# A change to a kernel

A Trainium2 kernel in raw Bass. Each change is traced through the code before it is run; then its result is given, and at the end why.

## The inputs

From the reference program:

~~~python
D_MODEL = 1024
BATCH = 1
SEQ = 2048
DEPTH = 1
N_MIXERS = 4
BLOCK = 128
EPS = 1e-6
SB_HEADS = 16
SB_HEAD_DIM = D_MODEL // SB_HEADS
SB_WIDTH = SB_HEADS * SB_HEAD_DIM
GM_WIDTH = 2 * D_MODEL
GM_CHUNK = 128
GM_GROUPS = 16
CV_WIDTH = 2 * D_MODEL
CV_KERNEL = 31
FX_HEADS = 16
FX_HEAD_DIM = D_MODEL // FX_HEADS
FX_WIDTH = FX_HEADS * FX_HEAD_DIM
kernel_name = "hybrid_sb_gmlp_conv_fox_trunk"
_drawn_inputs = setup_inputs
def setup_inputs(seed: int = 0) -> dict:
    key = jax.random.key(seed)
    ks = iter(jax.random.split(key, 32))
    nA, nB, nC, nD = _layer_counts()
    f32 = jnp.float32
    def nrm(shape, scale):
        return jax.random.normal(next(ks), shape, f32) * scale
    def gain(n, width):
        return 1.0 + nrm((n, width), 0.02)
    d_in = D_MODEL ** -0.5
    return {
        "x": nrm((BATCH, SEQ, D_MODEL), 1.0),
        "a_norm": gain(nA, D_MODEL),
        "a_w_in": nrm((nA, D_MODEL, 4 * SB_WIDTH), d_in),
        "a_w_out": nrm((nA, SB_WIDTH, D_MODEL), SB_WIDTH ** -0.5),
        "b_norm": gain(nB, D_MODEL),
        "b_w_in": nrm((nB, D_MODEL, 3 * GM_WIDTH), d_in),
        "b_v_ln_g": gain(nB, GM_WIDTH),
        "b_v_ln_b": nrm((nB, GM_WIDTH), 0.02),
        "b_w_s": nrm((nB, GM_GROUPS, GM_CHUNK, GM_CHUNK), GM_CHUNK ** -0.5),
        "b_b_s": 1.0 + nrm((nB, GM_GROUPS, GM_CHUNK), 0.1),
        "b_w_out": nrm((nB, GM_WIDTH, D_MODEL), GM_WIDTH ** -0.5),
        "c_norm": gain(nC, D_MODEL),
        "c_w_in": nrm((nC, D_MODEL, 3 * CV_WIDTH), d_in),
        "c_conv_w": nrm((nC, CV_KERNEL, CV_WIDTH), CV_KERNEL ** -0.5),
        "c_conv_b": nrm((nC, CV_WIDTH), 0.02),
        "c_ln_g": gain(nC, CV_WIDTH),
        "c_ln_b": nrm((nC, CV_WIDTH), 0.02),
        "c_w_out": nrm((nC, CV_WIDTH, D_MODEL), CV_WIDTH ** -0.5),
        "d_norm": gain(nD, D_MODEL),
        "d_w_in": nrm((nD, D_MODEL, 4 * FX_WIDTH + FX_HEADS), d_in),
        "d_b_f": 3.0 + nrm((nD, FX_HEADS), 0.5),
        "d_w_out": nrm((nD, FX_WIDTH, D_MODEL), FX_WIDTH ** -0.5),
        "final_norm": 1.0 + nrm((D_MODEL,), 0.02),
    }
def setup_inputs(seed=0):
    import zlib
    import numpy as np
    out = dict(_drawn_inputs(seed))
    spreads = {}
    factors = {'a_norm': 4.658, 'final_norm': 2.825}
    for name, (base, spread) in spreads.items():
        noise = np.random.default_rng([zlib.crc32(name.encode()), seed]).standard_normal(out[name].shape)
        drawn = base * np.exp(spread * noise) if base else spread * noise
        out[name] = __import__('jax').numpy.asarray(drawn.astype(out[name].dtype))
    for name, factor in factors.items():
        out[name] = (out[name] * factor).astype(out[name].dtype)
    return out
~~~

## The kernel

This version passes the check below. Parts that the changes do not touch are left out, as marked.

~~~python
import concourse.bass as bass
from concourse import mybir
from contextlib import ExitStack
F32 = mybir.dt.float32
F32R = mybir.dt.float32r
BF16 = mybir.dt.bfloat16
ALU = mybir.AluOpType
ACT = mybir.ActivationFunctionType
P = 128
S = 2048
D = 1024
H = 16
DH = D // H
KT = D // P
NB = S // P
CH = 512
NC = S // CH
CB = CH // P
EPS = 1e-6
Z_SCALE = DH ** -0.5
HD = D // 2
HH = H // 2
GB = 2
GT = GB * P
SCRATCH = 1024
KB = 1024
AT_IDENT = SCRATCH + 128
AT_HT_HI = AT_IDENT + 512
AT_HT_LO = AT_HT_HI + 64 * KB
BASE = AT_HT_LO + 64 * KB
AT_W = [(BASE + 8 * KB * b, BASE + 8 * KB * b + 4 * KB) for b in range(2)]
AT_Y = BASE + 16 * KB
AT_X = BASE + 24 * KB
AT_U = BASE + 32 * KB
AT_RT = BASE + 56 * KB
AT_DV = BASE + 68 * KB
AT_OST = BASE + 80 * KB
AT_A = BASE + 84 * KB
AT_B = BASE + 86 * KB
AT_MASK = BASE + 88 * KB
AT_VT = BASE + 90 * KB
AT_SMALL = AT_VT + 512
AT_WV = [(BASE, BASE + 16 * KB), (BASE + 32 * KB, BASE + 48 * KB)]
AT_XT = [BASE + 64 * KB, BASE + 68 * KB, BASE + 72 * KB]
AT_XROW = [BASE + 76 * KB, BASE + 84 * KB]
AT_VST = AT_OST
AT_JUNK = BASE + 92 * KB
AT_VFIRST = AT_U + 16 * KB
AT_PAIR = BASE + 76 * KB
AT_WO_HI = AT_HT_HI
AT_WO_LO = AT_HT_LO
AT_SLOT = [(AT_HT_HI + 32 * KB, AT_HT_HI + 40 * KB, AT_HT_LO + 32 * KB),
           (AT_HT_HI + 48 * KB, AT_HT_HI + 56 * KB, AT_HT_LO + 48 * KB)]
AT_SLOT += [(BASE + at * KB, BASE + (at + 8) * KB, BASE + (at + 16) * KB) for at in (0, 24, 48)]
AT_XAGAIN = [AT_HT_LO + 40 * KB, AT_HT_LO + 44 * KB, BASE + 72 * KB, BASE + 76 * KB]
AT_NORM_ROW = AT_HT_LO + 56 * KB
AT_JUNK2 = AT_HT_LO + 60 * KB
AT_STAT2 = AT_HT_LO + 62 * KB
def place(nc, name, shape, dt, offset):
    return nc.alloc_sbuf_tensor_at(name, shape, dt, offset=offset)
def as_f32(ap):
    return ap.bitcast(F32)
QPM = 3 * KT
LAST_G = KT - 2
def column_tiles():
    tiles = []
    for i in range(KT):
        tiles += [("k", i), ("q", i)]
        if i >= 2:
            tiles.append(("g", i - 2))
    return tiles + [("g", i) for i in range(LAST_G, KT)]
def projection_groups():
    number = {tile: n for n, tile in enumerate(TILES)}
    order = []
    for i in range(KT):
        k, q = number["k", i], number["q", i]
        order += [(k, 0), (q, 0), (k, 1)] if i == 0 else [(k, 0), (k, 1), (q, 0)]
        order += [(k, 2), (k, 3), (q, 1), (q, 2), (q, 3)]
        if i >= 2:
            order += [(number["g", i - 2], c) for c in range(NC)]
    first, last = number["g", LAST_G], number["g", KT - 1]
    return order + [(first, 0), (first, 1), (last, 0), (last, 1), (first, 2), (last, 2), (first, 3), (last, 3)]
TILES = column_tiles()
GROUPS = projection_groups()
NT = len(TILES)
NG = len(GROUPS)
GROUP_OF = {(TILES[t][0], TILES[t][1], c): g for g, (t, c) in enumerate(GROUPS)}
FIRST_G = [min(g for g, (t, _) in enumerate(GROUPS) if t == n) for n in range(NT)]
FINAL_G = [max(g for g, (t, _) in enumerate(GROUPS) if t == n) for n in range(NT)]
def stores_through(g):
    return sum(16 if TILES[t][0] == "g" else 32 for t, _ in GROUPS[:g + 1])
GATES_STORED = stores_through(NG - 1)
def column_tile_index(tile):
    kind, pair = tile
    return {"q": 0, "k": KT, "g": 2 * KT}[kind] + pair
STEPS = [(h, c, j, r) for h in range(H) for c in range(NC) for j in range(c, NC) for r in range(CB)]
HS = len(STEPS) // H
NS = len(STEPS)
LEAD_SCORES = 9
LEAD_TURN = 2
LEAD_SCAN = 6
RU, RZ, RT, RO, RP = 3, 2, 3, 2, 2
TURN_AFTER = 4
BEFORE = 4
LEAD_FILL = 6
FILL_NUM, FILL_DEN = 697, 200
def filled(n):
    made = BEFORE * QPM + LEAD_FILL * min(n + 1 + LEAD_SCORES, LEAD_SCORES)
    return min(made + max(n + 1, 0) * FILL_NUM // FILL_DEN, NG * QPM)
def done_step(g):
    n = -LEAD_SCORES - 1
    while filled(n) < (g + 1) * QPM:
        n += 1
    return n
DONE = [done_step(g) for g in range(NG)]
LOAD_W = {DONE[FINAL_G[t - 2]] + 1: t for t in range(2, NT)}
HI_W = {n + 5: t for n, t in LOAD_W.items()}
LO_W = {n + 7: t for n, t in LOAD_W.items()}
GROUPS_DONE = {n: [g for g in range(BEFORE, NG) if DONE[g] == n] for n in range(-LEAD_SCORES, NS + 8)}
WO_FROM = DONE[GROUP_OF["g", KT - 1, 1]] + 1
def each_head(offsets):
    return {max(HS * h + at, -LEAD_SCORES): (h, j) for h in range(H) for j, at in enumerate(offsets) if h or j > 1}
PAIR_LOAD = each_head((-17, -14, -10, -3))
PAIR_DIF = each_head((-14, -11, -7, 0))
PAIR_HI = each_head((-12, -9, -5, 2))
PAIR_LO = each_head((-10, -7, -3, 4))
TG = S // GT
OUTM = GB * 2 * QPM
RG = len(AT_SLOT)
RX = len(AT_XAGAIN)
SHORT_FROM = DONE[GROUP_OF["g", KT - 1, 2]] + 1
REST_FROM = max(DONE[NG - 1] + 1, NS - HS + 4 * CB + 3)
PIECE = 2
PIECES = KT // PIECE
PIECE_STEP = [SHORT_FROM + 5, SHORT_FROM + 7, SHORT_FROM + 9, REST_FROM + 2] + [REST_FROM + 5 + 2 * i for i in range(PIECES)]
SUM_AT = {n: i for i, n in enumerate(PIECE_STEP)}
GATE_AT = {n + 2: i for i, n in enumerate(PIECE_STEP)}
LOW_AT = {n + 4: i for i, n in enumerate(PIECE_STEP)}
OUT_FROM = REST_FROM + 5
OUT_FILL = 6
def out_filled(n):
    return min(max(n + 1 - OUT_FROM, 0) * OUT_FILL, OUTM)
def score_cols(m):
    _, c, j, r = STEPS[m]
    return r * P if j == c else 0
def sigma_block(m):
    _, c, j, r = STEPS[m]
    return CB - 1 - r if j == c else r
def turn_width(m):
    _, c, j, _ = STEPS[m]
    return (sigma_block(m) + 1) * P if j == c else CH
def chunk_end(m):
    h, c, j, r = STEPS[m]
    return NC * h + c if j == NC - 1 and r == CB - 1 else None
def inside(m):
    return 0 <= m < NS
CHAIN = 5
def rms_chain(nc, dve, chain, count, mean_sq, root, recip, tmp):
    def link(ins):
        nonlocal count
        ins.then_inc(chain, 1)
        count = count + 1
        dve.wait_ge(chain, count)
    link(nc.vector.reciprocal(recip, root))
    link(nc.vector.tensor_tensor(tmp, recip, recip, ALU.mult))
    link(nc.vector.tensor_tensor(tmp, tmp, mean_sq, ALU.mult))
    link(nc.vector.tensor_scalar(tmp, tmp, -0.5, 1.5, ALU.mult, ALU.add))
    link(nc.vector.tensor_tensor(recip, recip, tmp, ALU.mult))
    return count
def all_stages(nc, x, xT, a_norm, w_v, w_qkg, w_out, v_dram, qk_hi, qk_lo, g_dram, o_hi, o_lo,
                         final_norm, out):
    with ExitStack() as ctx:
        def sem(name):
            return ctx.enter_context(nc.semaphore(name))
        def sems(name, count):
            return [sem(f"{name}{n}") for n in range(count)]
        ident = place(nc, "ident", [P, P], F32, AT_IDENT)
# ... lines 178 to 204 left out
        rt_lo = [place(nc, f"r_turned_lo{n}", [P, CH], F32R, AT_RT + 4 * KB * n + 2 * KB) for n in range(RT)]
        o_st = [place(nc, f"o_stage{n}", [P, CH], F32, AT_OST + 2 * KB * n) for n in range(RO)]
        unbroken = place(nc, "unbroken", [P, CH], F32, AT_MASK)
        vT = place(nc, "v_first_T", [P, KT, NB], F32, AT_VT)
        wo_hi = place(nc, "wo_hi", [P, KT, D], F32R, AT_WO_HI)
        wo_lo = place(nc, "wo_lo", [P, KT, D], F32R, AT_WO_LO)
        wo_raw = place(nc, "w_out_raw", [P, KT, D], F32, AT_WO_LO)
        oa = [place(nc, f"o_part_hi{n}", [P, KT, GT], F32, at[0]) for n, at in enumerate(AT_SLOT)]
        ob = [place(nc, f"o_part_lo{n}", [P, KT, GT], F32, at[1]) for n, at in enumerate(AT_SLOT)]
        gt = [place(nc, f"gate{n}", [P, KT, GT], F32, at[2]) for n, at in enumerate(AT_SLOT)]
        m_hi = [place(nc, f"gated_hi{n}", [P, KT, GT], F32R, at[1]) for n, at in enumerate(AT_SLOT)]
        m_lo = [place(nc, f"gated_lo{n}", [P, KT, GT], F32R, at[2]) for n, at in enumerate(AT_SLOT)]
        xy = [place(nc, f"x_again{n}", [P, D], F32, at) for n, at in enumerate(AT_XAGAIN)]
# ... lines 218 to 221 left out
        def pb(name):
            return ctx.enter_context(nc.psum_tensor(name, [P, CH], F32))
# ... lines 224 to 262 left out
        s_plo = sem("made_lo_ready")
# ... lines 264 to 269 left out
        s_t = sem("turned")
        s_hi = sem("r_hi_ready")
        s_lo = sem("r_lo_ready")
        s_dvused = sem("dv_chunk_used")
        s_o = sem("o_ready")
        s_ost = sem("o_evacuated")
        s_woraw = sems("w_out_raw_loaded", KT)
        s_wohi = sem("w_out_hi_ready")
        s_wolo = sem("w_out_lo_ready")
        s_oout = sems("o_stored", RO)
        s_gst = sem("made_stored")
        s_in = sems("group_loaded", RG)
        s_first = sem("first_group_last_k_loaded")
        s_psum = sem("piece_summed")
        s_pstart = sem("piece_started")
        s_pgated = sem("piece_gated")
# ... lines 286 to 304 left out
        def block_of(s):
            return s // CB, slice((s % CB) * P, (s % CB + 1) * P)
        def piece_ks(i):
            k = i % PIECES * PIECE
            return slice(k, k + PIECE)
        def y_banks(n):
            return y_ps[max(n - 1, 0) % len(y_ps)]
        def quarter(q):
            return slice(2 * q, 2 * q + 2)
        def v_stored(eng, v):
            eng.wait_ge(s_vout[v % 2], sum(32 if n % NB else 16 for n in range(v % 2, v + 1, 2)))
        def dv_free(eng, h, j):
            if h and j < NC - 1:
                eng.wait_ge(s_dvused, (NC - 1) * (h - 1) + j + 1)
            if h and j == NC - 1:
                eng.wait_ge(s_o, NC * h)
        with nc.Block() as block:
            @block.sync
            def _(sp):
                def load_x(s):
                    if s >= 2:
                        sp.wait_ge(s_sumsq, s - 1)
                    sp.dma_start(xrow[s % 2][:], x[s * P:(s + 1) * P, :]).then_inc(s_x[s % 2], 16)
                def load_xT(n):
                    if n >= 3:
                        sp.wait_ge(s_hlo, n - 2)
                    sp.dma_start(xt[n % 3][:], xT[n % NB]).then_inc(s_xT[n % 3], 16)
                def load_wv(f, q):
                    sp.dma_start(wv_raw[f][:, quarter(q), :], w_v[f, :, quarter(q), :]).then_inc(s_wvraw[f][q], 16)
                def load_pair(h, j):
                    d = NC * h + j
                    if d >= 2:
                        sp.wait_ge(s_dlo, d - 1)
                    blocks = slice(j * CB, (j + 1) * CB)
                    sp.dma_start(va[d % 2][:], v_dram[h, 0:P, blocks, :]).then_inc(s_va[d % 2], 16)
                    sp.dma_start(vb[d % 2][:], v_dram[h, 1:P + 1, blocks, :]).then_inc(s_va[d % 2], 16)
                def load_w(t):
                    if t >= 2:
                        sp.wait_ge(s_p, FINAL_G[t - 2] + 1)
                    sp.dma_start(w_raw[t % 2][:], w_qkg[column_tile_index(TILES[t])]).then_inc(s_wraw[t % 2], 16)
                def load_k(h, j):
                    sp.wait_ge(s_gst, stores_through(GROUP_OF["k", h // 2, j]))
                    if h:
                        sp.wait_ge(s_z, STEPS.index((h - 1, j, j, CB - 1)) + 1)
                    rows, cols = slice(D + h * DH, D + (h + 1) * DH), slice(j * CH, (j + 1) * CH)
                    sp.dma_start(as_f32(k_parts[0:DH, cols]), qk_hi[rows, cols]).then_inc(s_k[j], 16)
                    sp.dma_start(as_f32(k_parts[DH:P, cols]), qk_lo[rows, cols]).then_inc(s_k[j], 16)
                def load_q(h, c):
                    sp.wait_ge(s_gst, stores_through(GROUP_OF["q", h // 2, c]))
                    before = (h, c - 2) if c >= 2 else (h - 1, c + 2)
                    if before[0] >= 0:
                        sp.wait_ge(s_z, STEPS.index((*before, NC - 1, CB - 1)) + 1)
                    rows, cols = slice(h * DH, (h + 1) * DH), slice(c * CH, (c + 1) * CH)
                    for tile, top, bottom in ((q_parts, qk_hi, qk_lo), (q_swapped, qk_lo, qk_hi)):
                        sp.dma_start(as_f32(tile[c % 2][0:DH, :]), top[rows, cols]).then_inc(s_q[c % 2], 16)
                        sp.dma_start(as_f32(tile[c % 2][DH:P, :]), bottom[rows, cols]).then_inc(s_q[c % 2], 16)
                def chunk_stored(c):
                    sp.wait_ge(s_oout[c % RO], 32 * ((NC * (H - 1) + c) // RO + 1))
                def load_group(t, k, loaded):
                    rows, cols = slice(k.start * P, k.stop * P), slice(t * GT, (t + 1) * GT)
                    for tile, src in ((oa, o_hi), (ob, o_lo), (gt, g_dram)):
                        sp.dma_start(tile[t % RG][:, k, :], src[rows, cols].rearrange("(k p) t -> p k t", p=P)).then_inc(loaded, 16)
                def load_xy(b):
                    if b >= RX:
                        sp.wait_ge(s_stored[b % RX], 16 * (b // RX))
                    sp.dma_start(xy[b % RX][:], x[b * P:(b + 1) * P, :]).then_inc(s_xy[b % RX], 16)
                sp.dma_start(norm_col[:], a_norm).then_inc(s_norm, 16)
                load_wv(0, 0)
                load_xT(0)
                sp.wait_ge(s_wvraw[0][0], 16)
                load_xT(1)
                load_wv(0, 1)
                load_wv(0, 2)
                load_x(0)
# ... lines 379 to 387 left out
                sp.wait_ge(s_zero, 1)
                sp.dma_start(v_dram[:, P, NB - 1, :], zeros[:]).then_inc(s_zrow, 16)
                for s in range(NB):
                    load_xT(NB + s)
                    if s == 3:
                        sp.wait_ge(s_v, NB)
                        load_w(0)
                        load_w(1)
                sp.wait_ge(s_v, 2 * NB)
                for v in range(2 * NB - 2, 2 * NB):
                    v_stored(sp, v)
                sp.wait_ge(s_zrow, 16)
                sp.dma_start(v_first[:].rearrange("t (h n) -> t h n", h=H),
                             v_dram[:, 0, :, :].rearrange("h t n -> t h n")).then_inc(s_vfirst, 16)
                load_pair(0, 0)
                load_pair(0, 1)
# ... lines 404 to 407 left out
                for n in range(-LEAD_SCORES, NS):
# ... lines 409 to 427 left out
                            load_k(h, 3)
                            load_q(h, 1)
                        if at == 12:
                            load_q(h, 2)
                        if at == 19:
                            load_q(h, 3)
                    if WO_FROM <= n < WO_FROM + KT:
                        k = n - WO_FROM
                        if k == 0:
                            sp.wait_ge(s_p, GROUP_OF["g", KT - 1, 1] + 1)
                        sp.dma_start(wo_raw[:, k, :], w_out[k * P:(k + 1) * P, :]).then_inc(s_woraw[k], 16)
                    if n == SHORT_FROM:
                        sp.wait_ge(s_p, GROUP_OF["g", KT - 1, 2] + 1)
                        sp.wait_ge(s_gst, stores_through(GROUP_OF["g", KT - 1, 0]))
                        for par in range(2):
                            sp.wait_ge(s_oout[par], 32 * (H - 2) * NC // 2)
                        load_group(0, slice(0, KT - 1), s_in[0])
                    if n == SHORT_FROM + 2:
                        for b in range(2):
                            load_xy(b)
                    if n == REST_FROM:
                        chunk_stored(0)
                        load_group(0, slice(KT - 1, KT), s_first)
                        sp.wait_ge(s_p, NG)
                        load_group(1, slice(0, KT), s_in[1])
                        sp.dma_start(norm_row[:], final_norm.rearrange("(a n) -> a n", a=1).to_broadcast([P, D])).then_inc(s_nrow, 16)
                    if n == NS - LEAD_SCORES:
                        sp.wait_ge(s_z, NS)
                        sp.wait_ge(s_gst, GATES_STORED)
                        chunk_stored(1)
                        load_group(2, slice(0, KT), s_in[2])
                    if n == NS - 1:
                        sp.wait_ge(s_t, NS)
                        load_group(3, slice(0, KT), s_in[3])
                sp.wait_ge(s_o, H * NC)
                load_xy(2)
                load_xy(3)
# ... lines 465 to 478 left out
            def _(pool):
                nc.gpsimd.memset(ident[:], 0.0).then_inc(s_ident, 1)
                pool.wait_ge(s_ident, 1)
                nc.gpsimd.affine_select(out=ident[:], in_=ident[:], compare_op=ALU.not_equal, fill=1.0, base=0,
                                        pattern=[[-1, P]], channel_multiplier=1).then_inc(s_ident, 1)
                nc.gpsimd.memset(unbroken[:], 1.0).then_inc(s_const, 1)
                pool.wait_ge(s_const, 1)
                nc.gpsimd.affine_select(out=unbroken[:], in_=unbroken[:], compare_op=ALU.is_ge, fill=0.0, base=0,
                                        pattern=[[-1, CH]], channel_multiplier=1).then_inc(s_const, 1)
                pool.wait_ge(s_norm, 16)
                for t in range(NT):
                    pool.wait_ge(s_wraw[t % 2], 16 * (t // 2 + 1))
                    for k in range(KT):
                        last = nc.gpsimd.tensor_scalar(w_raw[t % 2][:, k, :], w_raw[t % 2][:, k, :], norm_col[:, k:k + 1], None, ALU.mult)
                    last.then_inc(s_wnormed, 1)
                for k in range(KT):
                    pool.wait_ge(s_wohi, k + 1)
                    nc.gpsimd.tensor_tensor(wo_lo[:, k, :], wo_raw[:, k, :], as_f32(wo_hi[:, k, :]), ALU.subtract).then_inc(s_wolo, 1)
                for t in range(2, TG):
                    pool.wait_ge(s_in[t % RG], 48 * (t // RG + 1))
                    nc.gpsimd.tensor_tensor(oa[t % RG][:], oa[t % RG][:], ob[t % RG][:], ALU.add).then_inc(s_sum, 1)
                    pool.wait_ge(s_sum, t - 1)
                    blocks = oa[t % RG][:].rearrange("p k (b t) -> p k b t", t=P)
                    start_v = vT[:, :, t * GB:(t + 1) * GB].unsqueeze(3).to_broadcast([P, KT, GB, P])
                    nc.gpsimd.tensor_tensor(blocks, blocks, start_v, ALU.add).then_inc(s_start, 1)
            @block.tensor
            def _(pe):
                def turn_scale(s):
                    c, tok = block_of(s)
                    pe.wait_ge(s_chain, CHAIN * (s + 1))
                    nc.tensor.transpose(row_ps[c][:, tok], scale[:, s:s + 1].to_broadcast([P, P]), ident[:]).then_inc(s_row, 1)
                def products(v, ks):
# ... lines 511 to 577 left out
                def weigh(m):
                    h, c, j, r = STEPS[m]
                    w = turn_width(m)
                    if c == 0 and r == 0:
                        pe.wait_ge(s_dlo, NC * h + j + 1)
                    begin, end = j == c and r == 0, j == NC - 1 and r == CB - 1
                    if begin and NC * h + c:
                        pe.wait_ge(s_ost, NC * h + c)
                    pe.wait_ge(s_lo, m + 1)
                    weights = dv_head[:, j * CB + sigma_block(m), :]
                    nc.tensor.matmul(o_ps[:, 0:w], weights, rt_hi[m % RT][:, 0:w], start=begin, stop=False)
                    last = nc.tensor.matmul(o_ps[:, 0:w], weights, rt_lo[m % RT][:, 0:w], start=False, stop=end)
                    if end:
                        last.then_inc(s_o, 1)
                    elif j == c and r == CB - 1:
                        last.then_inc(s_dvused, 1)
                def put_out(start, stop):
                    for i in range(start, stop):
                        t, half, m = i // OUTM, i // QPM, i % QPM
                        n, f, k = half // 2, half % 2, m // 3
                        if i == 0:
                            pe.wait_ge(s_wolo, KT)
                            pe.wait_ge(s_plo, NG)
                        if half == 0 and m % (3 * PIECE) == 0:
                            pe.wait_ge(s_plow, k // PIECE + 1)
                        if i == OUTM:
                            pe.wait_ge(s_plow, 2 * PIECES)
                        if t >= 2 and i % OUTM == 0:
                            pe.wait_ge(s_mlo, t - 1)
                        if m == 0 and n == 1:
                            pe.wait_ge(s_res, f + 1)
                        if m == 0 and n >= len(y_ps) + 1:
                            pe.wait_ge(s_res, 2 * (n - len(y_ps)) + f + 1)
                        a, b = ((m_hi, wo_hi), (m_hi, wo_lo), (m_lo, wo_hi))[m % 3]
                        tok = slice(n % GB * P, (n % GB + 1) * P)
# ... lines 613 to 636 left out
            def _(act):
                def square(s):
                    act.wait_ge(s_x[s % 2], 16 * (s // 2 + 1))
                    if s:
                        act.wait_ge(s_sumsq, s)
                    nc.scalar.activation(junk[:], xrow[s % 2][:], ACT.Square, accum_out=stat[:, s, 0:1]).then_inc(s_sumsq, 1)
                def root(s):
                    act.wait_ge(s_mean, s + 1)
                    nc.scalar.activation(stat[:, s, 2:3], stat[:, s, 1:2], ACT.Sqrt).then_inc(s_root, 1)
                def h_hi(n):
                    c, tok = block_of(n % NB)
                    if n < NB:
                        act.wait_ge(s_xT[n % 3], 16 * (n // 3 + 1))
                    else:
                        act.wait_ge(s_scaled, n - NB + 1)
                        act.wait_ge(s_v, n + 1)
                    nc.scalar.activation(hT_hi[:, c, :, tok], xt[n % 3][:], ACT.Copy).then_inc(s_hhi, 1)
                def wv_high(f, q):
                    act.wait_ge(s_wvraw[f][q], 16)
                    for k in range(2 * q, 2 * q + 2):
                        last = nc.scalar.activation(wv_hi[f][:, k, :], wv_raw[f][:, k, :], ACT.Copy, scale=norm_col[:, k:k + 1])
                    last.then_inc(s_wvhi, 1)
# ... lines 659 to 671 left out
                def dv_hi(h, j):
                    d = NC * h + j
                    act.wait_ge(s_dif, d + 1)
                    dv_free(act, h, j)
                    nc.scalar.activation(dv_head[:, j * CB:(j + 1) * CB, 0:DH], va[d % 2][:], ACT.Copy).then_inc(s_dhi, 1)
                def weight_hi(t):
                    act.wait_ge(s_wnormed, t + 1)
                    nc.scalar.activation(w_hi[t % 2][:], w_raw[t % 2][:], ACT.Copy).then_inc(s_whi, 1)
                def made_high(g):
                    kind = TILES[GROUPS[g][0]][0]
                    act.wait_ge(s_p, g + 1)
                    if g:
                        act.wait_ge(s_gst, stores_through(g - 1))
                    if kind == "g":
                        nc.scalar.activation(as_f32(made_hi[:]), p_ps[g % RP][:], ACT.Sigmoid).then_inc(s_phi, 1)
                    else:
                        nc.scalar.activation(made_hi[:], p_ps[g % RP][:], ACT.Copy).then_inc(s_phi, 1)
                def store_made(g):
                    t, c = GROUPS[g]
                    kind, pair = TILES[t]
                    cols = slice(c * CH, (c + 1) * CH)
                    row = pair * P + (D if kind == "k" else 0)
                    act.wait_ge(s_plo, g + 1)
                    if kind == "g":
                        act.dma_start(g_dram[row:row + P, cols], as_f32(made_lo[:])).then_inc(s_gst, 16)
                    else:
                        act.dma_start(qk_hi[row:row + P, cols], as_f32(made_hi[:])).then_inc(s_gst, 16)
                        act.dma_start(qk_lo[row:row + P, cols], as_f32(made_lo[:])).then_inc(s_gst, 16)
                def stick(m):
                    w = CH - score_cols(m)
                    act.wait_ge(s_z, m + 1)
                    nc.scalar.activation(u_t[(m // CB) % RU][STEPS[m][3]][:, 0:w], z_ps[m % RZ][:, 0:w],
                                         ACT.Sigmoid, scale=-Z_SCALE).then_inc(s_u, 1)
                def hi(m):
                    w = turn_width(m)
                    act.wait_ge(s_t, m + 1)
                    nc.scalar.activation(rt_hi[m % RT][:, 0:w], t_ps[m % RT][:, 0:w], ACT.Copy).then_inc(s_hi, 1)
                def empty(e):
                    act.wait_ge(s_o, e + 1)
                    if e >= RO:
                        act.wait_ge(s_oout[e % RO], 32 * (e // RO))
                    nc.scalar.activation(o_st[e % RO][:], o_ps[:], ACT.Copy).then_inc(s_ost, 1)
                def store_o(e):
                    h, c = e // NC, e % NC
                    rows, cols = slice(h * DH, (h + 1) * DH), slice(c * CH, (c + 1) * CH)
                    act.wait_ge(s_ost, e + 1)
                    act.dma_start(o_hi[rows, cols], o_st[e % RO][0:DH, :]).then_inc(s_oout[e % RO], 16)
                    act.dma_start(o_lo[rows, cols], o_st[e % RO][DH:P, :]).then_inc(s_oout[e % RO], 16)
                def piece_start(i):
                    t, k = i // PIECES, piece_ks(i)
                    act.wait_ge(s_psum, i + 1)
                    for j in range(k.start, k.stop):
                        for b in range(GB):
                            part = oa[t][:, j, b * P:(b + 1) * P]
                            first = t * GB + b
                            last = nc.scalar.activation(part, part, ACT.Identity, bias=vT[:, j, first:first + 1])
                    last.then_inc(s_pstart, 1)
                def piece_high(i):
                    t, k = i // PIECES, piece_ks(i)
                    act.wait_ge(s_pgated, i + 1)
                    nc.scalar.activation(m_hi[t][:, k, :], oa[t][:, k, :], ACT.Copy).then_inc(s_phigh, 1)
                def gated_high(t):
                    act.wait_ge(s_gated, t - 1)
                    nc.scalar.activation(m_hi[t % RG][:], oa[t % RG][:], ACT.Copy).then_inc(s_mhi, 1)
                def y_root(n):
                    act.wait_ge(s_ymean, n + 1)
                    nc.scalar.activation(stat2[:, n % RX, 2:3], stat2[:, n % RX, 1:2], ACT.Sqrt).then_inc(s_yroot, 1)
# ... lines 739 to 780 left out
                empty_v(NB - 1)
                for s in range(NB):
                    empty_v(NB + s)
                    h_hi(NB + s)
                    if s in (7, 9):
                        weight_hi((s - 7) // 2)
                made_high(0)
                store_made(0)
                made_high(1)
                store_made(1)
                dv_hi(0, 0)
                dv_hi(0, 1)
                for g in range(2, BEFORE):
                    made_high(g)
                    store_made(g)
                act.wait_ge(s_vturned, 1)
                nc.scalar.activation(vT[:].rearrange("p k b -> p (k b)"), t_ps[2][:, 0:KT * NB], ACT.Copy).then_inc(s_vT, 1)
                for v in range(2 * NB - 2, 2 * NB):
                    v_stored(act, v)
                for n in range(-LEAD_SCORES, NS + 2):
                    ended = chunk_end(n - 1) if inside(n - 1) else None
                    if ended is not None:
                        empty(ended)
                    if inside(n + LEAD_SCORES):
                        stick(n + LEAD_SCORES)
                    if ended is not None:
                        store_o(ended)
                    if inside(n + LEAD_TURN):
                        hi(n + LEAD_TURN)
                    for g in GROUPS_DONE.get(n - 3, []):
                        store_made(g)
                    for g in GROUPS_DONE[n]:
                        made_high(g)
                    if n in HI_W:
                        weight_hi(HI_W[n])
                    if n in PAIR_HI:
                        dv_hi(*PAIR_HI[n])
                    if n in SUM_AT:
                        piece_start(SUM_AT[n])
                    if n in GATE_AT:
                        piece_high(GATE_AT[n])
                    k = (n - WO_FROM - 3) // 2
                    if (n - WO_FROM) % 2 and 0 <= k < KT:
                        act.wait_ge(s_woraw[k], 16)
                        nc.scalar.activation(wo_hi[:, k, :], wo_raw[:, k, :], ACT.Copy).then_inc(s_wohi, 1)
                for t in range(1, TG):
                    if t + 1 < TG:
                        gated_high(t + 1)
                    for b in range(GB):
                        finish(GB * (t - 1) + b)
                for n in range(GB * (TG - 1), NB - 1):
# ... lines 832 to 834 left out
            def _(dve):
                def mean(s):
                    dve.wait_ge(s_sumsq, s + 1)
                    nc.vector.tensor_scalar(stat[:, s, 1:2], stat[:, s, 0:1], 1.0 / D, EPS, ALU.mult, ALU.add).then_inc(s_mean, 1)
                def chain(s):
                    dve.wait_ge(s_root, s + 1)
                    rms_chain(nc, dve, s_chain, CHAIN * s, stat[:, s, 1:2], stat[:, s, 2:3], scale[:, s:s + 1], stat[:, s, 3:4])
# ... lines 842 to 848 left out
                def h_lo(n):
                    c, tok = block_of(n % NB)
                    dve.wait_ge(s_hhi, n + 1)
                    nc.vector.tensor_tensor(hT_lo[:, c, :, tok], xt[n % 3][:], as_f32(hT_hi[:, c, :, tok]),
                                            ALU.subtract).then_inc(s_hlo, 1)
                def wv_low(f, q):
                    dve.wait_ge(s_wvhi, 4 * f + q + 1)
                    for k in range(2 * q, 2 * q + 2):
                        last = nc.vector.scalar_tensor_tensor(wv_lo[f][:, k, :], wv_raw[f][:, k, :], norm_col[:, k:k + 1],
                                                              as_f32(wv_hi[f][:, k, :]), ALU.mult, ALU.subtract)
                    last.then_inc(s_wvlo, 1)
                def dif(h, j):
                    d = NC * h + j
                    dve.wait_ge(s_va[d % 2], 32 * (d // 2 + 1))
                    nc.vector.tensor_tensor(va[d % 2][:], vb[d % 2][:], va[d % 2][:], ALU.subtract).then_inc(s_dif, 1)
                def dv_low(h, j):
                    d = NC * h + j
                    dve.wait_ge(s_dhi, d + 1)
                    blocks = slice(j * CB, (j + 1) * CB)
                    nc.vector.tensor_tensor(dv_head[:, blocks, DH:P], va[d % 2][:], as_f32(dv_head[:, blocks, 0:DH]),
                                            ALU.subtract).then_inc(s_dlo, 1)
                def weight_lo(t):
                    dve.wait_ge(s_whi, t + 1)
                    nc.vector.tensor_tensor(w_lo[t % 2][:], w_raw[t % 2][:], as_f32(w_hi[t % 2][:]), ALU.subtract).then_inc(s_wlo, 1)
                def made_low(g):
                    kind = TILES[GROUPS[g][0]][0]
                    dve.wait_ge(s_phi, g + 1)
                    if kind == "g":
                        nc.vector.tensor_tensor(as_f32(made_lo[:]), p_ps[g % RP][:], as_f32(made_hi[:]), ALU.mult).then_inc(s_plo, 1)
                    else:
                        nc.vector.tensor_tensor(made_lo[:], p_ps[g % RP][:], as_f32(made_hi[:]), ALU.subtract).then_inc(s_plo, 1)
                def scan(m):
                    _, c, j, r = STEPS[m]
# ... lines 882 to 890 left out
                def lo(m):
                    w = turn_width(m)
                    dve.wait_ge(s_hi, m + 1)
                    nc.vector.tensor_tensor(rt_lo[m % RT][:, 0:w], t_ps[m % RT][:, 0:w],
                                            as_f32(rt_hi[m % RT][:, 0:w]), ALU.subtract).then_inc(s_lo, 1)
                def piece_sum(i):
                    t, k = i // PIECES, piece_ks(i)
                    dve.wait_ge(s_in[t], 48)
                    if i == PIECES - 1:
                        dve.wait_ge(s_first, 48)
                    nc.vector.tensor_tensor(oa[t][:, k, :], oa[t][:, k, :], ob[t][:, k, :], ALU.add).then_inc(s_psum, 1)
                def piece_gate(i):
                    t, k = i // PIECES, piece_ks(i)
                    dve.wait_ge(s_pstart, i + 1)
                    nc.vector.tensor_tensor(oa[t][:, k, :], oa[t][:, k, :], gt[t][:, k, :], ALU.mult).then_inc(s_pgated, 1)
                def piece_low(i):
                    t, k = i // PIECES, piece_ks(i)
                    dve.wait_ge(s_phigh, i + 1)
                    nc.vector.tensor_tensor(m_lo[t][:, k, :], oa[t][:, k, :], as_f32(m_hi[t][:, k, :]), ALU.subtract).then_inc(s_plow, 1)
                def gated(t):
                    dve.wait_ge(s_start, t - 1)
                    nc.vector.tensor_tensor(oa[t % RG][:], oa[t % RG][:], gt[t % RG][:], ALU.mult).then_inc(s_gated, 1)
                def gated_low(t):
                    dve.wait_ge(s_mhi, t - 1)
                    nc.vector.tensor_tensor(m_lo[t % RG][:], oa[t % RG][:], as_f32(m_hi[t % RG][:]), ALU.subtract).then_inc(s_mlo, 1)
# ... lines 916 to 955 left out
                for s in range(NB):
                    if s + 1 < NB:
                        scaled(s + 1)
                    h_lo(NB + s)
                    if s in (7, 9):
                        weight_lo((s - 7) // 2)
                made_low(0)
                made_low(1)
                dif(0, 0)
                dif(0, 1)
                dv_low(0, 0)
                dv_low(0, 1)
                for g in range(2, BEFORE):
                    made_low(g)
                dve.wait_ge(s_const, 2)
                for n in range(-LEAD_SCORES, NS + 2):
                    for g in GROUPS_DONE.get(n - 2, []):
                        made_low(g)
                    if inside(n + LEAD_SCAN):
                        scan(n + LEAD_SCAN)
                    if inside(n):
                        lo(n)
# ... lines 978 to 1006 left out
def stick_breaking_layer(nc, x, xT, a_norm, w_v, w_qkg, w_out, final_norm, out):
    def scratch(name, shape, dt):
        return nc.dram_tensor(name, shape, dt, kind="Internal").ap()
    v_dram = scratch("v_rows", [H, P + 1, NB, DH], F32)
    qk_hi = scratch("qk_hi_cols", [2 * D, S], F32)
    qk_lo = scratch("qk_lo_cols", [2 * D, S], F32)
    g_dram = scratch("gate_cols", [D, S], F32)
    o_hi = scratch("o_hi_cols", [D, S], F32)
    o_lo = scratch("o_lo_cols", [D, S], F32)
    all_stages(nc, x, xT, a_norm, w_v, w_qkg, w_out, v_dram, qk_hi, qk_lo, g_dram, o_hi, o_lo, final_norm, out)
def kernel(**inputs):
    import numpy as np
    import concourse.bacc as bacc
    from concourse.bass_utils import run_bass_kernel_spmd
    w_in = np.asarray(inputs["a_w_in"])[0]
    w_v = w_in[:, 2 * D:3 * D].reshape(KT, P, D // CH, CH).transpose(2, 1, 0, 3)
    w_qkg = np.concatenate([w_in[:, :2 * D], w_in[:, 3 * D:]], axis=1).reshape(KT, P, 3 * KT, P).transpose(2, 1, 0, 3)
    x = np.ascontiguousarray(np.asarray(inputs["x"])[0, ::-1])
    arrays = {
        "in_x": x,
        "in_xT": np.ascontiguousarray(x.reshape(NB, P, KT, P).transpose(0, 3, 2, 1)),
        "in_a_norm": np.ascontiguousarray(np.asarray(inputs["a_norm"])[0].reshape(KT, P).T),
        "in_w_v": np.ascontiguousarray(w_v),
        "in_w_qkg": np.ascontiguousarray(w_qkg),
        "in_w_out": np.ascontiguousarray(np.asarray(inputs["a_w_out"])[0]),
        "in_final_norm": np.ascontiguousarray(np.asarray(inputs["final_norm"])),
    }
    nc = bacc.Bacc("TRN2", target_bir_lowering=False, num_devices=1, dynamic_dma_scratch_size=SCRATCH)
    args = [nc.dram_tensor(name, a.shape, mybir.dt.from_np(a.dtype), kind="ExternalInput").ap() for name, a in arrays.items()]
    out = nc.dram_tensor("out", (S, D), F32, kind="ExternalOutput").ap()
    stick_breaking_layer(nc, *args, out)
    result = run_bass_kernel_spmd(nc, [arrays], core_ids=[0]).results[0]["out"]
    return np.ascontiguousarray(result[::-1])[None]
~~~

## The check

Each version is built for the chip and then run in the instruction-level simulator with its race detector on. The run must end, and the outputs must be finite and agree with the reference within bounds. A version can fail by a data race, a semaphore race, a deadlock, NaN or inf, wrong values, a read of memory that it has not written, or a refusal by the build. The simulator fills memory that was never written with NaN and refuses most reads of bytes that still belong to an earlier tile. The race detector takes semaphore waits and drains, with what follows from them, as order. Queue order serves between TensorE's matmuls and transposes, except in the row-tile case below; on another engine it does not order a compute instruction's write after an earlier compute instruction's read, whatever the distance. It also counts as data races, when nothing orders them, two engines on one PSUM bank and 32-partition quadrant, reads included; two matmuls from different row tiles of one tiling mode into one bank and quadrant; and two Pool instructions in which different Q7 cores both read or both write the same 16 partitions, the cores being counted from each operand's start partition. A wait on an engine's compute instruction covers its earlier compute instructions. Most reads of SBUF or PSUM bytes last written under another tensor's name are refused, padding included.

## Change 1, to the kernel above

~~~diff
--- before.py
+++ after.py
@@ -47,6 +47,7 @@
 AT_JUNK = BASE + 92 * KB
 AT_VFIRST = AT_U + 16 * KB
 AT_PAIR = BASE + 76 * KB
+AT_WSTAGE = BASE + 16 * KB
 AT_WO_HI = AT_HT_HI
 AT_WO_LO = AT_HT_LO
 AT_SLOT = [(AT_HT_HI + 32 * KB, AT_HT_HI + 40 * KB, AT_HT_LO + 32 * KB),
@@ -79,7 +80,7 @@
         if i >= 2:
             order += [(number["g", i - 2], c) for c in range(NC)]
     first, last = number["g", LAST_G], number["g", KT - 1]
-    return order + [(first, 0), (first, 1), (last, 0), (last, 1), (first, 2), (last, 2), (first, 3), (last, 3)]
+    return order + [(first, 2), (first, 0), (last, 2), (last, 0), (first, 1), (last, 1), (first, 3), (last, 3)]
 TILES = column_tiles()
 GROUPS = projection_groups()
 NT = len(TILES)
@@ -103,7 +104,7 @@
 TURN_AFTER = 4
 BEFORE = 4
 LEAD_FILL = 6
-FILL_NUM, FILL_DEN = 697, 200
+FILL_NUM, FILL_DEN = 677, 200
 def filled(n):
     made = BEFORE * QPM + LEAD_FILL * min(n + 1 + LEAD_SCORES, LEAD_SCORES)
     return min(made + max(n + 1, 0) * FILL_NUM // FILL_DEN, NG * QPM)
@@ -118,6 +119,7 @@
 LO_W = {n + 7: t for n, t in LOAD_W.items()}
 GROUPS_DONE = {n: [g for g in range(BEFORE, NG) if DONE[g] == n] for n in range(-LEAD_SCORES, NS + 8)}
 WO_FROM = DONE[GROUP_OF["g", KT - 1, 1]] + 1
+WO_AT = {WO_FROM + k: k for k in range(KT)}
 def each_head(offsets):
     return {max(HS * h + at, -LEAD_SCORES): (h, j) for h in range(H) for j, at in enumerate(offsets) if h or j > 1}
 PAIR_LOAD = each_head((-17, -14, -10, -3))
@@ -129,14 +131,16 @@
 RG = len(AT_SLOT)
 RX = len(AT_XAGAIN)
 SHORT_FROM = DONE[GROUP_OF["g", KT - 1, 2]] + 1
-REST_FROM = max(DONE[NG - 1] + 1, NS - HS + 4 * CB + 3)
+LAST_K_FROM = NS - HS + 4 * CB + 3
+REST_FROM = DONE[NG - 1] + 1
 PIECE = 2
 PIECES = KT // PIECE
-PIECE_STEP = [SHORT_FROM + 5, SHORT_FROM + 7, SHORT_FROM + 9, REST_FROM + 2] + [REST_FROM + 5 + 2 * i for i in range(PIECES)]
+PIECE_STEP = [SHORT_FROM + 4, SHORT_FROM + 8, SHORT_FROM + 12, LAST_K_FROM + 4] + [REST_FROM + at for at in (6, 7, 8, 10)]
+LAST_PIECE_STEP = PIECE_STEP[-1] + 4
 SUM_AT = {n: i for i, n in enumerate(PIECE_STEP)}
 GATE_AT = {n + 2: i for i, n in enumerate(PIECE_STEP)}
 LOW_AT = {n + 4: i for i, n in enumerate(PIECE_STEP)}
-OUT_FROM = REST_FROM + 5
+OUT_FROM = REST_FROM
 OUT_FILL = 6
 def out_filled(n):
     return min(max(n + 1 - OUT_FROM, 0) * OUT_FILL, OUTM)
@@ -167,7 +171,7 @@
     link(nc.vector.tensor_scalar(tmp, tmp, -0.5, 1.5, ALU.mult, ALU.add))
     link(nc.vector.tensor_tensor(recip, recip, tmp, ALU.mult))
     return count
-def all_stages(nc, x, xT, a_norm, w_v, w_qkg, w_out, v_dram, qk_hi, qk_lo, g_dram, o_hi, o_lo,
+def all_stages(nc, x, xT, a_norm, w_v, w_qkg, w_out, wo_parts, v_dram, qk_hi, qk_lo, g_dram, o_hi, o_lo,
                          final_norm, out):
     with ExitStack() as ctx:
         def sem(name):
@@ -208,7 +212,9 @@
         vT = place(nc, "v_first_T", [P, KT, NB], F32, AT_VT)
         wo_hi = place(nc, "wo_hi", [P, KT, D], F32R, AT_WO_HI)
         wo_lo = place(nc, "wo_lo", [P, KT, D], F32R, AT_WO_LO)
-        wo_raw = place(nc, "w_out_raw", [P, KT, D], F32, AT_WO_LO)
+        stage_raw = [place(nc, f"w_out_raw{n}", [P, D], F32, AT_WSTAGE + 4 * KB * n) for n in range(2)]
+        stage_lo = [place(nc, f"w_out_lo{n}", [P, D], F32R, AT_WSTAGE + 4 * KB * n) for n in range(2)]
+        stage_hi = [place(nc, f"w_out_hi{n}", [P, D], F32R, AT_WSTAGE + 8 * KB + 4 * KB * n) for n in range(2)]
         oa = [place(nc, f"o_part_hi{n}", [P, KT, GT], F32, at[0]) for n, at in enumerate(AT_SLOT)]
         ob = [place(nc, f"o_part_lo{n}", [P, KT, GT], F32, at[1]) for n, at in enumerate(AT_SLOT)]
         gt = [place(nc, f"gate{n}", [P, KT, GT], F32, at[2]) for n, at in enumerate(AT_SLOT)]
@@ -273,9 +279,11 @@
         s_dvused = sem("dv_chunk_used")
         s_o = sem("o_ready")
         s_ost = sem("o_evacuated")
-        s_woraw = sems("w_out_raw_loaded", KT)
+        s_woraw = sems("w_out_raw_loaded", 2)
         s_wohi = sem("w_out_hi_ready")
         s_wolo = sem("w_out_lo_ready")
+        s_wost = sems("w_out_parts_stored", 2)
+        s_wo = sem("w_out_parts_loaded")
         s_oout = sems("o_stored", RO)
         s_gst = sem("made_stored")
         s_in = sems("group_loaded", RG)
@@ -342,6 +350,15 @@
                     if t >= 2:
                         sp.wait_ge(s_p, FINAL_G[t - 2] + 1)
                     sp.dma_start(w_raw[t % 2][:], w_qkg[column_tile_index(TILES[t])]).then_inc(s_wraw[t % 2], 16)
+                def load_out_weight(k):
+                    if k >= 2:
+                        sp.wait_ge(s_wost[k % 2], 32 * (k // 2))
+                    sp.dma_start(stage_raw[k % 2][:], w_out[k * P:(k + 1) * P, :]).then_inc(s_woraw[k % 2], 16)
+                def store_out_weight(k):
+                    rows = slice(k * P, (k + 1) * P)
+                    sp.wait_ge(s_wolo, k + 1)
+                    sp.dma_start(wo_parts[0][rows, :], as_f32(stage_hi[k % 2][:])).then_inc(s_wost[k % 2], 16)
+                    sp.dma_start(wo_parts[1][rows, :], as_f32(stage_lo[k % 2][:])).then_inc(s_wost[k % 2], 16)
                 def load_k(h, j):
                     sp.wait_ge(s_gst, stores_through(GROUP_OF["k", h // 2, j]))
                     if h:
@@ -368,8 +385,8 @@
                     if b >= RX:
                         sp.wait_ge(s_stored[b % RX], 16 * (b // RX))
                     sp.dma_start(xy[b % RX][:], x[b * P:(b + 1) * P, :]).then_inc(s_xy[b % RX], 16)
+                load_wv(0, 0)
                 sp.dma_start(norm_col[:], a_norm).then_inc(s_norm, 16)
-                load_wv(0, 0)
                 load_xT(0)
                 sp.wait_ge(s_wvraw[0][0], 16)
                 load_xT(1)
@@ -393,6 +410,12 @@
                         sp.wait_ge(s_v, NB)
                         load_w(0)
                         load_w(1)
+                    if 0 <= s - 4 < KT:
+                        load_out_weight(s - 4)
+                    if 0 <= s - 6 < KT:
+                        store_out_weight(s - 6)
+                for n in range(2):
+                    sp.wait_ge(s_wost[n], 32 * (KT // 2))
                 sp.wait_ge(s_v, 2 * NB)
                 for v in range(2 * NB - 2, 2 * NB):
                     v_stored(sp, v)
@@ -431,27 +454,30 @@
                             load_q(h, 2)
                         if at == 19:
                             load_q(h, 3)
-                    if WO_FROM <= n < WO_FROM + KT:
-                        k = n - WO_FROM
+                    if n in WO_AT:
+                        k = WO_AT[n]
                         if k == 0:
                             sp.wait_ge(s_p, GROUP_OF["g", KT - 1, 1] + 1)
-                        sp.dma_start(wo_raw[:, k, :], w_out[k * P:(k + 1) * P, :]).then_inc(s_woraw[k], 16)
+                        for tile, parts in ((wo_hi, wo_parts[0]), (wo_lo, wo_parts[1])):
+                            sp.dma_start(as_f32(tile[:, k, :]), parts[k * P:(k + 1) * P, :]).then_inc(s_wo, 16)
                     if n == SHORT_FROM:
                         sp.wait_ge(s_p, GROUP_OF["g", KT - 1, 2] + 1)
-                        sp.wait_ge(s_gst, stores_through(GROUP_OF["g", KT - 1, 0]))
+                        sp.wait_ge(s_gst, stores_through(GROUP_OF["g", LAST_G - 1, NC - 1]))
                         for par in range(2):
-                            sp.wait_ge(s_oout[par], 32 * (H - 2) * NC // 2)
-                        load_group(0, slice(0, KT - 1), s_in[0])
+                            sp.wait_ge(s_oout[par], 32 * 2 * LAST_G * NC // 2)
+                        load_group(0, slice(0, LAST_G), s_in[0])
                     if n == SHORT_FROM + 2:
                         for b in range(2):
                             load_xy(b)
+                    if n == LAST_K_FROM:
+                        sp.wait_ge(s_gst, stores_through(GROUP_OF["g", KT - 1, 0]))
+                        chunk_stored(0)
+                        load_group(0, slice(LAST_G, KT), s_first)
                     if n == REST_FROM:
-                        chunk_stored(0)
-                        load_group(0, slice(KT - 1, KT), s_first)
                         sp.wait_ge(s_p, NG)
                         load_group(1, slice(0, KT), s_in[1])
                         sp.dma_start(norm_row[:], final_norm.rearrange("(a n) -> a n", a=1).to_broadcast([P, D])).then_inc(s_nrow, 16)
-                    if n == NS - LEAD_SCORES:
+                    if n == NS - 2:
                         sp.wait_ge(s_z, NS)
                         sp.wait_ge(s_gst, GATES_STORED)
                         chunk_stored(1)
@@ -491,9 +517,6 @@
                     for k in range(KT):
                         last = nc.gpsimd.tensor_scalar(w_raw[t % 2][:, k, :], w_raw[t % 2][:, k, :], norm_col[:, k:k + 1], None, ALU.mult)
                     last.then_inc(s_wnormed, 1)
-                for k in range(KT):
-                    pool.wait_ge(s_wohi, k + 1)
-                    nc.gpsimd.tensor_tensor(wo_lo[:, k, :], wo_raw[:, k, :], as_f32(wo_hi[:, k, :]), ALU.subtract).then_inc(s_wolo, 1)
                 for t in range(2, TG):
                     pool.wait_ge(s_in[t % RG], 48 * (t // RG + 1))
                     nc.gpsimd.tensor_tensor(oa[t % RG][:], oa[t % RG][:], ob[t % RG][:], ALU.add).then_inc(s_sum, 1)
@@ -596,7 +619,9 @@
                         t, half, m = i // OUTM, i // QPM, i % QPM
                         n, f, k = half // 2, half % 2, m // 3
                         if i == 0:
-                            pe.wait_ge(s_wolo, KT)
+                            pe.wait_ge(s_wo, 32 * KT)
+                            pe.wait_ge(s_plo, NG - 1)
+                        if i == QPM:
                             pe.wait_ge(s_plo, NG)
                         if half == 0 and m % (3 * PIECE) == 0:
                             pe.wait_ge(s_plow, k // PIECE + 1)
@@ -697,6 +722,9 @@
                     else:
                         act.dma_start(qk_hi[row:row + P, cols], as_f32(made_hi[:])).then_inc(s_gst, 16)
                         act.dma_start(qk_lo[row:row + P, cols], as_f32(made_lo[:])).then_inc(s_gst, 16)
+                def out_weight_hi(k):
+                    act.wait_ge(s_woraw[k % 2], 16 * (k // 2 + 1))
+                    nc.scalar.activation(stage_hi[k % 2][:], stage_raw[k % 2][:], ACT.Copy).then_inc(s_wohi, 1)
                 def stick(m):
                     w = CH - score_cols(m)
                     act.wait_ge(s_z, m + 1)
@@ -784,6 +812,9 @@
                     h_hi(NB + s)
                     if s in (7, 9):
                         weight_hi((s - 7) // 2)
+                    k = s - 4
+                    if 0 <= k < KT:
+                        out_weight_hi(k)
                 made_high(0)
                 store_made(0)
                 made_high(1)
@@ -797,7 +828,7 @@
                 nc.scalar.activation(vT[:].rearrange("p k b -> p (k b)"), t_ps[2][:, 0:KT * NB], ACT.Copy).then_inc(s_vT, 1)
                 for v in range(2 * NB - 2, 2 * NB):
                     v_stored(act, v)
-                for n in range(-LEAD_SCORES, NS + 2):
+                for n in range(-LEAD_SCORES, LAST_PIECE_STEP + 1):
                     ended = chunk_end(n - 1) if inside(n - 1) else None
                     if ended is not None:
                         empty(ended)
@@ -809,7 +840,7 @@
                         hi(n + LEAD_TURN)
                     for g in GROUPS_DONE.get(n - 3, []):
                         store_made(g)
-                    for g in GROUPS_DONE[n]:
+                    for g in GROUPS_DONE.get(n, []):
                         made_high(g)
                     if n in HI_W:
                         weight_hi(HI_W[n])
@@ -819,10 +850,6 @@
                         piece_start(SUM_AT[n])
                     if n in GATE_AT:
                         piece_high(GATE_AT[n])
-                    k = (n - WO_FROM - 3) // 2
-                    if (n - WO_FROM) % 2 and 0 <= k < KT:
-                        act.wait_ge(s_woraw[k], 16)
-                        nc.scalar.activation(wo_hi[:, k, :], wo_raw[:, k, :], ACT.Copy).then_inc(s_wohi, 1)
                 for t in range(1, TG):
                     if t + 1 < TG:
                         gated_high(t + 1)
@@ -867,6 +894,10 @@
                     blocks = slice(j * CB, (j + 1) * CB)
                     nc.vector.tensor_tensor(dv_head[:, blocks, DH:P], va[d % 2][:], as_f32(dv_head[:, blocks, 0:DH]),
                                             ALU.subtract).then_inc(s_dlo, 1)
+                def out_weight_lo(k):
+                    dve.wait_ge(s_wohi, k + 1)
+                    nc.vector.tensor_tensor(stage_lo[k % 2][:], stage_raw[k % 2][:], as_f32(stage_hi[k % 2][:]),
+                                            ALU.subtract).then_inc(s_wolo, 1)
                 def weight_lo(t):
                     dve.wait_ge(s_whi, t + 1)
                     nc.vector.tensor_tensor(w_lo[t % 2][:], w_raw[t % 2][:], as_f32(w_hi[t % 2][:]), ALU.subtract).then_inc(s_wlo, 1)
@@ -959,6 +990,8 @@
                     h_lo(NB + s)
                     if s in (7, 9):
                         weight_lo((s - 7) // 2)
+                    if 0 <= s - 4 < KT:
+                        out_weight_lo(s - 4)
                 made_low(0)
                 made_low(1)
                 dif(0, 0)
@@ -968,7 +1001,7 @@
                 for g in range(2, BEFORE):
                     made_low(g)
                 dve.wait_ge(s_const, 2)
-                for n in range(-LEAD_SCORES, NS + 2):
+                for n in range(-LEAD_SCORES, LAST_PIECE_STEP + 1):
                     for g in GROUPS_DONE.get(n - 2, []):
                         made_low(g)
                     if inside(n + LEAD_SCAN):
@@ -1013,7 +1046,8 @@
     g_dram = scratch("gate_cols", [D, S], F32)
     o_hi = scratch("o_hi_cols", [D, S], F32)
     o_lo = scratch("o_lo_cols", [D, S], F32)
-    all_stages(nc, x, xT, a_norm, w_v, w_qkg, w_out, v_dram, qk_hi, qk_lo, g_dram, o_hi, o_lo, final_norm, out)
+    wo_parts = [scratch(f"w_out_{part}_rows", [D, D], F32) for part in ("hi", "lo")]
+    all_stages(nc, x, xT, a_norm, w_v, w_qkg, w_out, wo_parts, v_dram, qk_hi, qk_lo, g_dram, o_hi, o_lo, final_norm, out)
 def kernel(**inputs):
     import numpy as np
     import concourse.bacc as bacc
~~~

### Trace

1. The hunks, in order.
   - `AT_WSTAGE = BASE + 16 * KB`: a new 16 KiB staging area.
   - `projection_groups`: the last eight groups become (6,2),(6,0),(7,2),(7,0),(6,1),(7,1),(6,3),(7,3).
   - `FILL_NUM` goes from 697 to 677, which moves the later `DONE` steps.
   - `WO_AT`, `LAST_K_FROM`, `REST_FROM`, `PIECE_STEP`, `LAST_PIECE_STEP` and `OUT_FROM`: new step numbers for the tail.
   - `all_stages` takes `wo_parts`, two DRAM scratch tensors.
   - `wo_raw` goes; `stage_raw`, `stage_lo`, `stage_hi` come, two of each.
   - `s_woraw` shrinks to 2; `s_wost[2]` and `s_wo` are added.
   - sync: `load_out_weight` and `store_out_weight`; `norm_col` moves behind the first `load_wv`; new calls in the `s` loop; a wait on `s_wost`; loads of `wo_hi`/`wo_lo` from DRAM; changed group loads.
   - gpsimd: the `wo_lo` subtraction is removed with its wait on `s_wohi`.
   - tensor: `put_out` waits on `s_wo`, then `s_plo` at `NG - 1` and at `NG`.
   - scalar: `out_weight_hi`, a longer step loop, `.get`, and the old `wo_hi` copy removed.
   - vector: `out_weight_lo` and a longer step loop.

2. Staging bytes. `stage_raw[n]` and `stage_lo[n]` lie at BASE+16K+4K·n, and `stage_hi[n]` at BASE+24K+4K·n, so 16K to 32K in all. `AT_WV[0]` is (BASE, BASE+16K) with 16 KiB each, so the staging covers the second operand of the first half of `w_v`. Is that operand still being read? The first load is at `s` = 4, and at `s` = 3 the sync engine passed `sp.wait_ge(s_v, NB)`, the completion of the 16th product. The Trainium skill's TensorE page states that matmuls complete in program order, so the earlier reads of that half are covered. This closes on the `s_v` line.

3. Later tenants of 16K to 32K are `AT_Y` and `AT_X`; their declarations are left out. The sync engine waits `s_wost[n]` at `32 * (KT // 2)` = 128 for both before the step loop with `load_k` and `load_q`. If that line is reached, the staging is finished by then.

4. The staging handshake, first trips. `load_out_weight(k)` is called at `s = k + 4` and `store_out_weight(k)` at `s = k + 6`, the load printed first in the body:
   `if 0 <= s - 4 < KT: load_out_weight(s - 4)` and then `if 0 <= s - 6 < KT: store_out_weight(s - 6)`.
   - `s` = 4: load 0 has no wait and raises `s_woraw[0]` to 16. ACT writes `stage_hi[0]`, `s_wohi` = 1; DVE writes `stage_lo[0]`, `s_wolo` = 1.
   - `s` = 5: load 1 has no wait; the same on buffer 1; `s_wolo` reaches 2.
   - `s` = 6: load 2 has `k >= 2`, so it runs `sp.wait_ge(s_wost[0], 32 * (2 // 2))`, that is, 32.

5. Who can bring `s_wost[0]` to 32 by then? The increments are the two DMAs in `store_out_weight(k)` with even `k`, 16 each. The first such call is `store_out_weight(0)`, at `s` = 6, behind `load_out_weight(2)` on the same engine. Its own wait, `s_wolo >= 1`, can be met, but the engine has not reached it.

6. Is there a second route? `s_wost` is named only at its creation, in these two helpers, and in the later wait for 128. The helpers are called only in this loop, and the stores are issued by sync alone; scalar and vector touch only `s_woraw`, `s_wohi` and `s_wolo`. The semaphore is new, so no omitted line carried over from the earlier version can raise it. An engine runs its own stream through one program counter, so a wait at the front holds back the store behind it. Value 0 against a needed 32: the sync engine stops for ever at `s` = 6.

7. Effect on the others. `load_xT(NB + 6)` was issued before the block, but `load_xT(NB + 7)` never is. `h_hi(NB + 7)` on ACT waits for the 16 of that DMA (n = 23, buffer 2, `16 * (23 // 3 + 1)` = 128), and `out_weight_hi(2)` waits `s_woraw[0]` = 32. ACT stops in the same loop; DVE stops on `s_hhi`; PE and Pool starve behind them. The run cannot end.

8. The moved norm load. `norm_col` now follows `load_wv(0, 0)`. It has its own semaphore `s_norm`, and Pool waits for 16 on it; the scalar waits on it are left out. The move changes neither count nor destination.

9. The tail, for faults that would come sooner or independently. `filled` reaches 2304 at n = 636, so `REST_FROM` = 637. Group (7,2) is number 90, done at 600, so `SHORT_FROM` = 601. Group (7,1) is number 93, done at 622, so `WO_FROM` = 623. `LAST_K_FROM` = 640 − 40 + 16 + 3 = 619. Chunk 2 is used last by group 90 and chunks 0 and 1 last by group 93, so the waits `s_p` 91 and 94 cover the regions reused. The gate store bound is group 87 for rows 0 to 5 and group 91 for rows 6 and 7. `32 * 2 * 6 * 4 // 2` = 768 equals twelve heads of two stores per parity. These close.

10. Pieces run at 605, 609, 613, 623, 643, 644, 645 and 647; the last low part is at 651, and the loops now end after 651. `out_filled` covers 637 to 652 at six per step; piece 3 is low at 627, before i = 18 needs it. The end of the TensorE loop is left out, so whether it carries the new `OUT_FROM` cannot be settled. All of this lies after the stop in step 6.

11. Operands. `out_weight_hi` writes a rounded copy from SBUF to SBUF, and `out_weight_lo` subtracts within SBUF, both at partition 0; the DMAs store through `as_f32`, so no cast arises. `stage_lo` overwrites `stage_raw` in place within one instruction. `stage_raw[0]` for `k` = 0 is written by the DMA under that name before ACT reads it. Nothing here fails before `s` = 6.

12. Weighing. The wait in `load_out_weight(2)` precedes, on one engine, the only store that can satisfy it; the cycle does not depend on timing and comes early in the run. The open TensorE loop end comes far later. The forecast is a hang of the sync engine in the second half of the value stage.

Verdict before the run: it deadlocks (chance of passing: 3 in 100).

### Result

The version deadlocked.

~~~text
DeadlockException: Deadlock detected!
simulate(): machine quiescent with 53 timeline(s) still parked — deadlock:
  core 0 I-12856: parked on SemWait { wait: SyncWait { sync_type: semaphore, id: 163, ant_name: Some("w_out_raw_loaded0"), wait_mode: sem_ge_imm, wait_value: Some(32), wait_reg: None }, receive_overhead_ns: 8 }
  core 0 I-1301: parked on SemWait { wait: SyncWait { sync_type: semaphore, id: 140, ant_name: Some("w_raw_loaded0"), wait_mode: sem_ge_imm, wait_value: Some(32), wait_reg: None }, receive_overhead_ns: 35 }
[cut]
~~~

## Trying a fix

Steps 5 and 6 found it. The two printed waits are followers: `w_out_raw_loaded0` at 32 is `out_weight_hi(2)`, `w_raw_loaded0` at 32 is Pool's `t` = 2. The sync line is cut. The repair must issue `store_out_weight(s - 6)` before `load_out_weight(s - 4)`.

~~~diff
--- before.py
+++ after.py
@@ -411,8 +411,8 @@
                         load_w(0)
                         load_w(1)
+                    if 0 <= s - 6 < KT:
+                        store_out_weight(s - 6)
                     if 0 <= s - 4 < KT:
                         load_out_weight(s - 4)
-                    if 0 <= s - 6 < KT:
-                        store_out_weight(s - 6)
                 for n in range(2):
                     sp.wait_ge(s_wost[n], 32 * (KT // 2))
~~~

At `s` = 6 store 0 needs only `s_wolo` = 1, from work on already loaded data, and its two DMAs give load 2 the 32 it awaits. The same holds through load 7; each buffer ends at 128. The wait still protects the staging bytes, and no memory is added. The risk is the tail that the hang hid: the left-out TensorE and vector loop parts must fit the new step numbers. The printed counts there agree, so a pass is likely. Chance of passing: 80 in 100.

The patched version passed the check.

The pass confirms that issuing each store before the load that reuses its slot removes the cycle; the patched version was not run on a chip. It cures the fault: the wait on `s_wost` stays, and the staging is kept. It gives up nothing of the change: sync still waits for both DMAs of `store_out_weight(k)` to land before it issues `load_out_weight(k + 2)`, as the change already asked. The forecast's left-out loop parts fit, as simulated.

## Why change 1 failed

The deciding rule comes from the code: an engine's wait that stands ahead, in that engine's own stream, of the only increments that can meet it is never met. Before the change no such wait existed: `wo_raw` held all `KT` blocks, each with its own semaphore, and no slot was reused. A chip would hang too, since the Trainium skill's page on debugging hangs names unsatisfiable semaphore waits as a cause; not run.

The trace in hindsight. Steps 4 to 6 decided it, and the result bears them out. Step 7 has two false claims. "`h_hi(NB + 7)` on ACT waits for the 16 of that DMA": for `n >= NB` the code waits on `s_scaled` (here 8) and `s_v` (24), not `s_xT`; and ACT parks earlier, at `out_weight_hi(2)` in `s` = 6. "DVE stops on `s_hhi`": ACT issues `h_hi(22)` before it parks, so at `s` = 6 DVE stops at `out_weight_lo(2)`, wanting `s_wohi` 3, or earlier inside the left-out `scaled(7)`. Step 2 rests partly on left-out `products`. Step 3's list of later tenants is incomplete: by `AT_SLOT`, group slots 2 and 3 also use bytes of 16K to 32K, and their loads too come after the waits for 128. Step 10's open doubt about the TensorE loop end is settled for the simulator, since the patched version differs only in the order of store and load.

To carry over. When one engine both refills a staging ring and issues the stores that free it, run its stream to the first reuse of a slot and check that the freeing store is issued before the refill's wait.
